# A change to a kernel

A Trainium2 kernel in raw Bass. Each change is traced through the code before it is run; then its result is given, and at the end why.

## The inputs

From the reference program:

~~~python
D_MODEL = 1024
BATCH = 1
SEQ = 256
DEPTH = 2
CHUNK = 64
N_MEM = 256
NORM_EPS = 1e-6
NEG_BIG = -1e30
GATE_CLIP = 60.0
MIX_WIDTH = D_MODEL
POOL_WIDTH = MIX_WIDTH // 2
POOL_WINDOWS = (2, 4, 8, 16)
POOL_GROUPS = len(POOL_WINDOWS)
POOL_GROUP_DIM = POOL_WIDTH // POOL_GROUPS
REC_WIDTH = MIX_WIDTH - POOL_WIDTH
REC_EXPAND = 128
REC_HEADS = REC_WIDTH // REC_EXPAND
REC_HEAD_DIM = REC_WIDTH // REC_HEADS
ATT_HEADS = 16
ATT_HEAD_DIM = MIX_WIDTH // ATT_HEADS
BAND_CHUNKS = 8
BAND = (BAND_CHUNKS + 1) * CHUNK
REL_CLIP = 256
MEM_HEADS = 4
MEM_HEAD_DIM = D_MODEL // MEM_HEADS
FF_DIM = 4 * D_MODEL
N_EVEN = (DEPTH + 1) // 2
N_ODD = DEPTH // 2
N_A_LAYERS = DEPTH // 2
N_B_LAYERS = DEPTH - N_A_LAYERS
HEAD_DIM = 64
SB_HEADS = D_MODEL // HEAD_DIM
SWA_Q_HEADS = D_MODEL // HEAD_DIM
SWA_KV_HEADS = 4
SWA_GROUP = SWA_Q_HEADS // SWA_KV_HEADS
WINDOW = 128
Q_BLOCK = 128
D_FF = 2816
ROPE_THETA = 10000.0
RMS_EPS = 1e-6
FFN_RES_SCALE = 0.5
def setup_inputs(seed=0):
    out = dict(first_inputs(seed))
    for name, value in second_inputs(seed + 1).items():
        if name != "x":
            out[name + "_2"] = value
    return out
def setup_inputs(seed=0):
    import zlib
    import numpy as np
    out = dict(_drawn_inputs(seed))
    spreads = {}
    factors = {'rec_out_gain': 2.774,
     'rel_bias': 4.163,
     'ffn1_norm_2': 8.0,
     'mix_norm_2': 8.0,
     'ffn2_norm_2': 8.0,
     'kv_norm_2': 8.0,
     'swa_sinks_2': 200.0,
     'final_norm_2': 23.749}
    for name, (base, spread) in spreads.items():
        noise = np.random.default_rng([zlib.crc32(name.encode()), seed]).standard_normal(out[name].shape)
        drawn = base * np.exp(spread * noise) if base else spread * noise
        out[name] = __import__('jax').numpy.asarray(drawn.astype(out[name].dtype))
    for name, factor in factors.items():
        out[name] = (out[name] * factor).astype(out[name].dtype)
    return out
~~~

## The kernel

This version passes the check below. Parts that the changes do not touch are left out, as marked.

~~~python
from contextlib import ExitStack
import numpy as np
import concourse.bass as bass
from concourse import mybir
P = 128
S = 256
TB = S // P
D = 1024
KT = D // P
CH = 256
RAW = 3
RING = 3
AHEAD = RING - 1
EPS = 1e-6
# ... lines 15 to 17 left out
FF = 4096
DFF = 2816
LEVELS = (64, 32, 16, 8, 4, 2, 1)
# ... lines 21 to 29 stand in the diff
CONTEXTS_BEHIND = {6: (0,), 7: (1,), 9: (2,), 10: (3,), 11: (4,), 12: (5,), 13: (6, 7)}
class Counts:
    def __init__(self, norm, rms, xn, turned, x, y, chunk, copied, hid, hid_hi, up, head, ctx, rot, front, summed, added):
        self.norm, self.rms, self.xn, self.turned, self.x, self.y = norm, rms, xn, turned, x, y
        self.chunk, self.copied, self.added = chunk, copied, added
        self.hid, self.hid_hi, self.up, self.head, self.ctx, self.rot, self.front, self.summed = hid, hid_hi, up, head, ctx, rot, front, summed
def constants():
# ... lines 37 to 42 left out
    for m in LEVELS:
        half = (i // m) % 2
# ... lines 45 to 49 left out
        same = (i[:, None] // (2 * m)) == (i[None, :] // (2 * m))
# ... lines 51 to 71 left out
    half = 32
# ... lines 73 to 86 left out
def build(nc, a, out):
# ... lines 88 to 97 left out
    def sem(name):
        return ctx.enter_context(nc.semaphore(name))
    with ctx:
        raw = sb("raw", [P, RAW, 2048])
        w_hi = sb("w_hi", [P, RING, 2048], f32r)
        w_lo = sb("w_lo", [P, RING, 2048], f32r)
        x = sb("x", [P, TB, D])
        xn = sb("xn", [P, TB, D])
# ... lines 106 to 110 left out
        gain = sb("gain", [P, 2, D])
        ident = sb("ident", [P, P])
        zeros = sb("zeros", [P, 512], bf16)
        stat = sb("stat", [P, 8, 2 * N_NORMS])
        eps = sb("eps", [P, 3])
# ... lines 116 to 118 left out
        Y = ctx.enter_context(nc.psum_tensor("Y", [P, 4, 512], f32))
        C = ctx.enter_context(nc.psum_tensor("C", [P, 4, 512], f32))
        used = [0]
        def room(cols, start=None):
# ... lines 123 to 133 left out
        scores = room(3 * 4 * P)
# ... lines 135 to 146 left out
        pool_c = [both[0].rearrange(flat), fall[0]]
        pooled = both[1]
        mem_x = tiles(arena[:, 4 * TB * 512:4 * TB * 512 + TB * D], TB)
# ... lines 150 to 156 stand in the diff
        SEEN = 3 * P
        SINKED = SEEN + 2
        front = room(2 * SEEN + 4 * S)
        pr_all = room(3 * 2 * SINKED)
        pT_all = room(3 * 2 * S)
        bias = [front[:, 2 * SEEN + i * 2 * S:2 * SEEN + (i + 1) * 2 * S] for i in range(2)]
# ... lines 163 to 190 left out
        chunk_done = sem("chunk_done")
# ... lines 192 to 196 left out
        squared = sem("squared")
        guessed = sem("guessed")
        x_ready = sem("x_ready")
        xn_ready = sem("xn_ready")
# ... lines 201 to 207 stand in the diff
        gate_summed, up_summed = sem("gate_summed"), sem("up_summed")
        front_ready, front_turned, front_hi = sem("front_ready"), sem("front_turned"), sem("front_hi")
        hid_hi = sem("hid_hi")
        hid_lo = sem("hid_lo")
        act_seq = sem("act_seq")
        dve_seq = sem("dve_seq")
        tokens_in = [sem(f"tokens_in{b}") for b in range(TB)]
        mem_in, ident_in = sem("mem_in"), sem("ident_in")
        setup = sem("setup")
        out_done = sem("out_done")
# ... lines 218 to 298 left out
        gain_rows = [ng[0, 0], a["mem_norm_gain"], *(ng[0, i] for i in range(1, 6)), *(ng[1, i] for i in range(6)),
                     a["ffn1_norm_2"][0], a["mix_norm_2"][0], a["ffn2_norm_2"][0], a["kv_norm_2"],
                     a["ffn1_norm_2"][1], a["mix_norm_2"][1], a["ffn2_norm_2"][1], a["final_norm_2"]]
        net = [("norm", "at"), ("even_cols", even_cols, even_to), ("even",), ("rows", "w_out_ab", 0),
# ... lines 303 to 321 left out
        N_REL, N_GLU = FF // CH, DFF // CH
# ... lines 323 to 349 left out
        before, so_far = [], dict(norm=0, rms=0, xn=0, turned=0, x=0, y=0, chunk=0, copied=0, hid=0,
# ... lines 351 to 360 left out
        for s, at in before:
# ... lines 362 to 411 left out
        def _(sp):
            def load(src, slot, at, first=False):
                if not first:
                    sp.wait_ge(lo_split, at - RAW + 1)
                sp.dma_start(raw[:, slot, :].rearrange("p (k n) -> p k n", k=src.shape[1]), src) \
                    .then_inc(loaded[slot], 16)
            def load_halves(src, n):
# ... lines 419 to 425 stand in the diff
                n = at.chunk
                if s[0] in ("mem_att", "even_cols", "kv_cols", "meanwhile"):
                    for i, spec in enumerate(s[1]):
# ... lines 429 to 432 left out
                        if s[0] == "even_cols" and i == RAW:
                            sp.dma_start(mem_x, a["mem"][0].rearrange("(b p) d -> p b d", p=P)).then_inc(mem_in, 16)
# ... lines 435 to 447 left out
                elif s[0] == "relu_ff":
                    l, end = s[1], n + 2 * N_REL - 1
                    load(col("w_ff1", l, 0), n % RAW, n)
                    with nc.sync.Fori(0, (N_REL - 1) // 3) as t:
                        for j in range(3):
                            up, down = n + 1 + 2 * j, n + 2 + 2 * j
# ... lines 454 to 456 left out
                elif s[0] == "swiglu":
                    wi, wo, l, end = s[1] + "_w_in_2", s[1] + "_w_out_2", s[2], n + 3 * N_GLU - 1
                    load(col(wi, l, 0), n % RAW, n)
                    load(col(wi, l, N_GLU), (n + 1) % RAW, n + 1)
                    with nc.sync.Fori(0, (N_GLU - 1) // 2) as t:
                        for j in range(2):
                            gate = n + 2 + 3 * j
                            load(col(wi, l, j + 1, t * (2 * CH)), gate % RAW, t * 6 + gate)
                            load(col(wi, l, N_GLU + j + 1, t * (2 * CH)), (gate + 1) % RAW, t * 6 + (gate + 1))
# ... lines 466 to 483 stand in the diff
                for b, (first, end) in enumerate(blocks):
                    p = probs[k % 3][:, :, first:end]
                    share = a_stat[:, 2, 4 * k + b:4 * k + 4:2][:, :, None].broadcast_to([P, 2, end - first])
                    last = nc.gpsimd.tensor_tensor(p, p, share, ALU.mult)
                last.then_inc(probs_scaled, 2)
            for s, at in before:
                if s[0] == "even_cols":
                    pool.wait_ge(half_hi, HALVED)
                if s[0] in ("norm", "post", "even_cols", "meanwhile", "kv_cols") and s != ("norm", "same") and at.norm > 0:
                    for i in range(at.norm, at.norm + (2 if s[0] == "meanwhile" else 1)):
                        if i >= 2:
                            pool.wait_ge(*gain_done[i - 2])
                        pool.dma_start(gain[:, i % 2, :], gain_rows[i].partition_broadcast(P)).then_inc(gains_in[i % 2], 16)
                if s[0] == "even_cols":
                    pool.dma_start(lb, a["rec_lb_logits"][0].partition_broadcast(P)).then_inc(lb_in, 16)
                    pool.wait_ge(chunk_done, at.chunk + 2)
                    for i in range(2):
                        pool.dma_start(pool_c[i], a["pool"][:, i * 4 * S:(i + 1) * 4 * S]).then_inc(pool_in, 16)
                    pool.wait_ge(chunk_done, at.chunk + 4)
# ... lines 503 to 507 left out
                elif s[0] == "kv_cols":
                    pool.wait_ge(x_ready, at.x)
# ... lines 510 to 513 left out
                elif s[0] == "swa":
# ... lines 515 to 519 left out
                    pool.wait_ge(x_ready, at.x)
# ... lines 521 to 525 left out
                    def times_cos(c):
# ... lines 527 to 532 left out
                        nc.gpsimd.tensor_tensor(tiles(rot[0], 2), halves(qT, c), cos, ALU.mult).then_inc(by_cos, 1)
# ... lines 534 to 543 left out
                elif s[0] == "att" and s[1] == "band":
                    pool.wait_ge(x_ready, at.x)
                    for i in range(2):
                        nc.gpsimd.memset(tiles(bias[i], 2)[64:P, :, 192:S], NEG).then_inc(bias_masked, 1)
# ... lines 548 to 562 left out
                elif s[0] == "att":
                    pool.wait_ge(x_ready, at.x)
# ... lines 565 to 567 left out
                    nc.gpsimd.tensor_scalar(unseen_b[:], mask[:, 0:P], -1.0, -NEG, ALU.add, ALU.mult).then_inc(unseen_ready, 1)
                    nc.gpsimd.tensor_copy(ident_b[:], ident[:]).then_inc(unseen_ready, 1)
        @block.scalar
        def _(act):
            seq = [0]
            def again(ins):
                seq[0] += 1
                ins.then_inc(act_seq, 1)
                act.wait_ge(act_seq, seq[0])
            def exp_and_ln():
                nc.scalar.preload_act_table_set("natural_log_exp_and_others")
            def hi(n, t=None):
# ... lines 580 to 583 left out
                if n >= RING:
                    act.wait_ge(chunk_done, step(6, n - RING + 1))
                nc.scalar.activation(w_hi[:, n % RING, :], raw[:, n % RAW, :], ACT.Copy).then_inc(hi_split, 1)
            def hi_front(n):
                act.wait_ge(half_in[n], 16)
                nc.scalar.activation(w_hi[:, n, 0:1024], raw[:, n, 0:1024], ACT.Copy).then_inc(half_hi, 1)
            def hi_back(n):
                act.wait_ge(loaded[n], 16)
                nc.scalar.activation(w_hi[:, n, 1024:2048], raw[:, n, 1024:2048], ACT.Copy).then_inc(hi_split, 1)
            def guess(src, b, at, shift=0):
                j = 2 * at.rms + b
                nc.scalar.activation(xn[:, b, :], src, ACT.Square, accum_out=stat[:, 0, j:j + 1]).then_inc(squared, 1)
                act.wait_ge(squared, j + 1 + shift)
                ln = nc.scalar.activation(stat[:, 1, j:j + 1], stat[:, 0, j:j + 1], ACT.Ln, bias=eps[:, 1:2], scale=4.0 / D)
# ... lines 598 to 605 stand in the diff
                        act.wait_ge(mem_in, 16)
                    elif at.x == 0:
                        act.wait_ge(tokens_in[b], 16)
                    else:
                        act.wait_ge(x_ready, at.x - 1 + b)
                    guess(mem_x[:, b, :] if to == "mem" else x[:, b, :], b, at)
            def norm_hi(to, at, banks, blocks=range(TB)):
                for b in blocks:
                    for h in range(2):
                        act.wait_ge(xt_ready, at.turned + 2 * b + h + 1)
                        nc.scalar.activation((mem_h if to == "mem" else at_h)[:, 4 * h:4 * h + 4, b * P:(b + 1) * P],
                                             tiles(banks[:, 2 * b + h, :], 4), ACT.Copy).then_inc(at_hi, 1)
            def x_guess(b, at, shift=0):
                act.wait_ge(x_ready, at.x - 1 + b)
                guess(x[:, b, :], b, at, shift)
            def y_guess(b, at, shift=0):
                if b == 0:
                    act.wait_ge(y_ready, at.y)
                else:
# ... lines 625 to 631 stand in the diff
                norm_hi("at", then, C, [1])
            def post_ahead(at, then, banks, late):
                y_guess(0, at)
# ... lines 635 to 638 left out
                x_guess(0, then, -1)
# ... lines 640 to 658 left out
            def post(at, behind_rows):
# ... lines 660 to 663 left out
            def copied(i, specs, to, at):
                if specs[i][3] == "W":
                    if to[i] is not None:
                        first = (i - 1) % 4
                        act.wait_ge(chunk_done, at.chunk + i + 1)
                        nc.scalar.activation(to[i], C[:, first:first + 2, :], ACT.Copy).then_inc(cols_copied, 2)
                    return
                act.wait_ge(chunk_done, at.chunk + i + 1)
                if specs is not even_cols:
                    nc.scalar.activation(to[i], two_banks(i)[:, :, 0:S], ACT.Copy).then_inc(half_copied, 1)
# ... lines 674 to 677 left out
            def part_copied(i, kind, at):
                if i == 0:
                    return
                if i == 1:
                    act.wait_ge(chunk_done, at.chunk + 2)
                    for b in range(TB):
                        nc.scalar.activation(vt[:, b, 0:512], value_banks(kind)[b], ACT.Copy).then_inc(cols_copied, 1)
# ... lines 685 to 762 left out
            def swiglu(at):
                n = at.chunk
                def gate(j, t=None):
                    step = (lambda k, v: v) if t is None else (lambda k, v: t * k + v)
                    act.wait_ge(gate_summed, step(2, at.up + j))
                    nc.scalar.activation(relu[j % 2], total[0], ACT.Silu).then_inc(cols_copied, 1)
                hi(n + AHEAD)
                act.wait_ge(chunk_done, n + 1)
                nc.scalar.activation(relu[0], Y[:, 0, :], ACT.Silu).then_inc(cols_copied, 1)
                hi(n + 1 + AHEAD)
                def three(j, t=None):
                    b = n + 2 + 3 * j + AHEAD
                    hi(b, t)
                    gate(j + 1, t)
                    if j == 0:
                        front_out(at).then_inc(front_hi, 1)
                    hi(b + 1, t)
                    hi(b + 2, t)
                three(0)
                with nc.scalar.Fori(0, GLU_TURNS) as t:
                    for j in range(1, 3):
                        three(j, t)
                for j in range(1 + 2 * GLU_TURNS, N_GLU - 1):
                    three(j)
# ... lines 787 to 797 left out
            def mem_att(specs, to, at):
                n, h0 = at.chunk, at.head
                def mem_exps(i):
# ... lines 801 to 803 left out
                    for b in range(TB):
                        j = 2 * i + b
                        last = nc.scalar.activation(pr[i % 3][:, b * S:(b + 1) * S], mem_bank(i)[:, b * S:(b + 1) * S], ACT.Exp,
                                                    bias=a_stat[:, 0, j:j + 1], scale=0.0625, accum_out=a_stat[:, 1, j:j + 1])
# ... lines 808 to 833 left out
            def exps(kind, p, at):
# ... lines 835 to 840 left out
                for h in (2 * p, 2 * p + 1):
                    act.wait_ge(scores_scaled, h0 + h + 1)
                    for b, (first, end) in enumerate(SEEN_BLOCKS if kind == "band" else ((0, P + 1), (P + 1, SINKED))):
                        j = 2 * h + b
                        last = nc.scalar.activation(probs[p % 3][:, h % 2, first:end], seen[h % 4][:, first:end], ACT.Exp, scale=-1.0,
                                                    bias=a_stat[:, 0, j:j + 1], accum_out=a_stat[:, 1, j:j + 1])
# ... lines 847 to 924 left out
            def even_cols_(specs, to, at):
                f = f_t.rearrange(flat)
                for i in range(len(specs)):
# ... lines 928 to 953 left out
                    elif i == 8:
# ... lines 955 to 961 left out
                        for g in range(4):
                            last = nc.scalar.activation(hid_pairs[0][:, g, :], Y[:, 2 + g // 2, g % 2 * S:(g % 2 + 1) * S], ACT.Copy,
                                                        scale=pscale[:, g:g + 1])
# ... lines 965 to 1026 left out
        def _(dve):
            V = nc.vector
            seq = [0]
            def again(ins):
                seq[0] += 1
                ins.then_inc(dve_seq, 1)
                dve.wait_ge(dve_seq, seq[0])
            def lo(n, t=None):
# ... lines 1035 to 1037 left out
                V.tensor_tensor(w_lo[:, n % RING, :], raw[:, n % RAW, :], w_hi[:, n % RING, :].bitcast(f32),
                                ALU.subtract).then_inc(lo_split, 1)
            def lo_part(n, i):
                dve.wait_ge(hi_split, n + 1)
                cols = slice(i * 1024, (i + 1) * 1024)
                return V.tensor_tensor(w_lo[:, n % RING, cols], raw[:, n % RAW, cols], w_hi[:, n % RING, cols].bitcast(f32), ALU.subtract)
            def lo_front(n):
                dve.wait_ge(half_hi, n + 1)
                V.tensor_tensor(w_lo[:, n, 0:1024], raw[:, n, 0:1024], w_hi[:, n, 0:1024].bitcast(f32),
                                ALU.subtract).then_inc(half_lo, 1)
            def lo_back(n):
                dve.wait_ge(hi_split, n + 1)
                V.tensor_tensor(w_lo[:, n, 1024:2048], raw[:, n, 1024:2048], w_hi[:, n, 1024:2048].bitcast(f32),
                                ALU.subtract).then_inc(lo_split, 1)
            def newton(guess, mean, scratch):
                again(V.tensor_tensor(scratch[0], guess, guess, ALU.mult))
                again(V.tensor_tensor(scratch[0], scratch[0], mean, ALU.mult))
                again(V.tensor_scalar(scratch[1], scratch[0], -0.5, 1.5, ALU.mult, ALU.add))
                again(V.tensor_tensor(scratch[2], guess, scratch[1], ALU.mult))
            def rms(b, at, shift):
                j = 2 * at.rms + b
                guess, v4, part, r = (stat[:, k, j:j + 1] for k in (2, 3, 4, 6))
# ... lines 1060 to 1065 stand in the diff
                    dve.wait_ge(first_gain_ready, 1)
                    by = Y[:, 0:2, :].rearrange(flat)
                else:
                    dve.wait_ge(gains_in[at.norm % 2], 16 * ((at.norm + 1) // 2))
                    by = gain[:, at.norm % 2, :]
                return V.scalar_tensor_tensor(xn[:, b, cols], src[:, cols], stat[:, 6, j:j + 1], by[:, cols], ALU.mult, ALU.mult)
            def norm_scale(to, at, blocks=range(TB), shift=0, parts=1):
                for b in blocks:
# ... lines 1074 to 1076 left out
                    for i in range(parts):
                        cols = slice(i * D // parts, (i + 1) * D // parts)
                        scaled(src, b, at, to == "same", cols).then_inc(xn_ready, 2 // parts)
            def norm_lo(to, at, banks, blocks=range(TB), some=range(2)):
                h, l = (mem_h, mem_l) if to == "mem" else (at_h, at_l)
                for b in blocks:
                    for k in some:
                        dve.wait_ge(at_hi, at.turned + 2 * b + k + 1)
                        part = (slice(None), slice(4 * k, 4 * k + 4), slice(b * P, (b + 1) * P))
# ... lines 1086 to 1094 stand in the diff
                    norm_lo(to, at, C, [0], [1])
                    lo_back(0)
                    norm_lo(to, at, C, [1])
# ... lines 1098 to 1105 left out
            def post_add(b):
                V.tensor_tensor(x[:, b, :], x[:, b, :], xn[:, b, :], ALU.add).then_inc(x_ready, 1)
            def post(at, behind_lo=False):
# ... lines 1109 to 1113 left out
            def post_ahead(at, then, banks, late):
# ... lines 1115 to 1126 left out
                    lo_part(then.chunk - 1 + AHEAD, 1).then_inc(lo_split, 1)
                norm_lo("at", then, banks, [1])
                if late:
# ... lines 1130 to 1135 stand in the diff
                if doubled:
                    lo_part(then.chunk - 1 + AHEAD, 0)
                    norm_scale("at", then, [1], 0, 2)
                    norm_lo("at", then, C, [1])
                    lo_part(then.chunk - 1 + AHEAD, 1).then_inc(lo_split, 1)
                    return
                lo_part(then.chunk - 1 + AHEAD, 0)
# ... lines 1143 to 1148 stand in the diff
                for i in range(n):
                    if n == 2 and i == 1:
                        added(1, to, at)
# ... lines 1152 to 1159 left out
            def add(factor, at, blocks=range(TB)):
                for b in blocks:
                    if b == 0:
                        dve.wait_ge(y_ready, at.y)
                    else:
                        dve.wait_ge(chunk_done, at.chunk)
                    V.scalar_tensor_tensor(x[:, b, :], Y[:, 2 * b:2 * b + 2, :].rearrange(flat), factor, x[:, b, :],
                                           ALU.mult, ALU.add).then_inc(x_ready, 1)
            def cols(first, n, at):
                for i in range(first, n):
                    lo(at.chunk + i + AHEAD)
            def added(i, to, at):
                dve.wait_ge(half_copied, at.added + i + 1)
                V.tensor_tensor(to[i], two_banks(i)[:, :, S:2 * S], to[i], ALU.add).then_inc(cols_added, 1)
            def part_added(i, k, kind, at):
                dve.wait_ge(half_copied, at.added + 2 * (i - 2) + k + 1)
                to, parts, size = qkv_half(i, k, kind)
                V.scalar_tensor_tensor(to, parts[1], size, to, ALU.mult, ALU.add).then_inc(cols_added, 1)
            def front_out(at, turned_hi, count):
                dve.wait_ge(turned_hi, count)
                V.tensor_tensor(hid_l[:, 0, :], Y[:, 2, :], hid_h[:, 0, :].bitcast(f32), ALU.subtract).then_inc(hid_lo, 1)
            def relu_ff(at):
                n = at.chunk
                def units(j, t=None):
                    dve.wait_ge(chunk_done, n + 2 * j if t is None else t * 6 + (n + 2 * j))
                    V.reduce_sum(tiles(total[j % 3], 2), halves_of(j % 2), X).then_inc(up_summed, 1)
                    dve.wait_ge(hid_hi, at.hid_hi + j + 1 if t is None else t * 3 + (at.hid_hi + j + 1))
                    V.tensor_tensor(hid_l[:, j % 3, :], full[j % 3], hid_h[:, j % 3, :].bitcast(f32),
                                    ALU.subtract).then_inc(hid_lo, 1)
                def last_sum(k):
# ... lines 1190 to 1192 left out
                    else:
                        dve.wait_ge(chunk_done, n + 2 * j)
                    V.reduce_sum(total[j % 3][:, k * S:(k + 1) * S], half_of_pair(j % 2, k), X).then_inc(up_summed, 1)
                def last_lo(k):
                    j, part = N_REL - 1, slice(k * S, (k + 1) * S)
                    dve.wait_ge(hid_hi, at.hid_hi + j + k + 1)
                    V.tensor_tensor(hid_l[:, j % 3, part], full[j % 3][:, part], hid_h[:, j % 3, part].bitcast(f32),
                                    ALU.subtract).then_inc(hid_lo, 1)
# ... lines 1201 to 1220 left out
            def swiglu(at):
                n = at.chunk
                def units(j, t=None):
                    step = (lambda k, v: v) if t is None else (lambda k, v: t * k + v)
                    dve.wait_ge(chunk_done, step(6, n + 3 * j + 1))
                    V.reduce_sum(tiles(total[1], 2), halves_of(1), X).then_inc(up_summed, 1)
                    dve.wait_ge(cols_copied, step(2, at.copied + j + 1))
                    dve.wait_ge(up_summed, step(2, at.summed + j))
                    up = total[1]
                    V.tensor_tensor(full[j % 2], up, relu[j % 2], ALU.mult)
                    V.tensor_tensor(hid_h[:, j % 2, :], up, relu[j % 2], ALU.mult).then_inc(up_used, 1)
                    dve.wait_ge(up_used, step(2, at.up + j))
                    V.tensor_tensor(hid_l[:, j % 2, :], full[j % 2], hid_h[:, j % 2, :].bitcast(f32),
                                    ALU.subtract).then_inc(hid_lo, 1)
                lo(n + AHEAD)
                lo(n + 1 + AHEAD)
                dve.wait_ge(chunk_done, n + 2)
                dve.wait_ge(cols_copied, at.copied + 1)
                V.tensor_tensor(full[0], Y[:, 1, :], relu[0], ALU.mult).then_inc(front_ready, 1)
                def gate(j, t=None):
                    step = (lambda k, v: v) if t is None else (lambda k, v: t * k + v)
                    dve.wait_ge(chunk_done, step(6, n + 3 * j))
                    if j >= 2:
                        dve.wait_ge(cols_copied, step(2, at.copied + j))
                    V.reduce_sum(tiles(total[0], 2), halves_of(0), X).then_inc(gate_summed, 1)
                def three(j, t=None):
                    b = n + 2 + 3 * j + AHEAD
                    lo(b, t)
                    gate(j + 1, t)
                    if j == 0:
                        front_out(at, front_hi, at.up // (N_GLU - 1) + 1)
                    lo(b + 1, t)
                    units(j + 1, t)
                    lo(b + 2, t)
                three(0)
                with nc.vector.Fori(0, GLU_TURNS) as t:
                    for j in range(1, 3):
                        three(j, t)
                for j in range(1 + 2 * GLU_TURNS, N_GLU - 1):
                    three(j)
# ... lines 1261 to 1504 left out
            def even(at):
                dve.wait_ge(chunk_done, at.chunk)
                V.tensor_copy(v_t, C[:, 0:2, :]).then_inc(v_copied, 1)
                dve.wait_ge(decays_hi, 1)
                V.tensor_tensor(f_l, tiles(f_t.rearrange(flat), 4), f_h.bitcast(f32), ALU.subtract).then_inc(decays_lo, 1)
                for l in range(2 + len(LEVELS)):
                    if l < 1 + len(LEVELS):
# ... lines 1512 to 1518 left out
                        V.tensor_tensor(by_half(both[l % 2], 1), by_half(q_d, 1), by_half(decay, 1), ALU.mult).then_inc(level_both, 1)
# ... lines 1520 to 1542 left out
                again(V.tensor_scalar(h_stat[:, 3, :], h_stat[:, 0, :], 1.0 / P, EPS, ALU.mult, ALU.add))
                newton(h_stat[:, 2, :], h_stat[:, 3, :], [h_stat[:, k, :] for k in range(4, 7)])
                for b in range(TB):
                    r = h_stat[:, 6, 4 * b:4 * b + 4][:, :, None].broadcast_to([P, 4, P])
                    again(V.tensor_tensor(tiles(xn[:, b, 0:512], 4), tiles(C[:, 2 + b, :], 4), r, ALU.mult))
                    V.tensor_tensor(xn[:, b, 0:512], xn[:, b, 0:512], g_t[:, b, :], ALU.mult).then_inc(rec_normed, 1)
                for b in range(TB):
                    dve.wait_ge(rec_hi, b + 1)
                    part = (slice(None), slice(4, 8), slice(b * P, (b + 1) * P))
# ... lines 1552 to 1557 stand in the diff
                elif s == ("norm", "ahead"):
                    (last, last_at) = before[i - 1]
                    if last[0] == "post":
# ... lines 1561 to 1568 stand in the diff
                    post(at)
                elif s[0] == "add":
                    add(s[1], at)
# ... lines 1572 to 1592 left out
        def _(pe):
            mm = nc.tensor.matmul
            def split_ready(n, t=None):
                pe.wait_ge(lo_split, n + 1 if t is None else t * 6 + (n + 1))
            def front_part(n, h, l, b, to, split, passes=(0, 2, 1)):
                wh, wl = (w[:, n % RING, :].rearrange("p (k c) -> p k c", k=KT) for w in (w_hi, w_lo))
                part = slice(b * P, (b + 1) * P)
                for j in passes:
# ... lines 1601 to 1604 left out
                    for k in range(KT):
                        if j != 1 and k % 4 == 0:
                            pe.wait_ge(at_hi if j == 0 else at_lo, split + 2 * b + k // 4 + 1)
                        still, moving = ((h, wh), (h, wl), (l, wh))[j]
# ... lines 1609 to 1620 left out
            def pair_chunk(n, hl, pair, t=None, some=range(2)):
                wh, wl = (w[:, n % RING, :].rearrange("p (k c) -> p k c", k=KT) for w in (w_hi, w_lo))
# ... lines 1623 to 1648 left out
            def col_chunk(n, kind, h, l, bank, t=None, split=None, some=range(2)):
# ... lines 1650 to 1652 left out
                wh, wl = (w[:, n % RING, :].rearrange("p (k c) -> p k c", k=KT) for w in (w_hi, w_lo))
# ... lines 1654 to 1671 left out
            def two_chunk(n, hl, banks, turned=None, some=range(2)):
# ... lines 1673 to 1675 left out
                wh, wl = (w[:, n % RING, :].rearrange("p (k c) -> p k c", k=KT) for w in (w_hi, w_lo))
# ... lines 1677 to 1684 left out
            def two_block(n, hl, banks, b, split, some=range(2)):
                wh = w_hi[:, n % RING, :].rearrange("p (k c) -> p k c", k=KT)
# ... lines 1687 to 1694 left out
            def two_lo(n, hl, banks, some=range(2)):
                wl = w_lo[:, n % RING, :].rearrange("p (k c) -> p k c", k=KT)
# ... lines 1697 to 1702 left out
            def wide_chunk(n, h, l, banks, part):
                split_ready(n)
                wh, wl = (w[:, n % RING, :].rearrange("p (k c) -> p k c", k=4) for w in (w_hi, w_lo))
# ... lines 1706 to 1712 left out
            def wide_front(n, at, banks, turn):
                split = at.turned - 4
                def part(i, b, j):
                    wh, wl = (w[:, (n + i) % RING, :].rearrange("p (k c) -> p k c", k=4) for w in (w_hi, w_lo))
# ... lines 1717 to 1721 left out
                    for k in range(4):
                        tokens = (slice(None), 4 * i + k, slice(b * P, (b + 1) * P))
                        still, moving = ((at_h, wh), (at_h, wl), (at_l, wh))[j]
# ... lines 1725 to 1736 left out
            def col_halves(n, bank, at=None):
                wh, wl = (w[:, n, :].rearrange("p (k c) -> p k c", k=KT) for w in (w_hi, w_lo))
                for i in range(2):
                    part = slice(i * P, (i + 1) * P)
                    for step, (half, j) in enumerate(((0, 0), (1, 0), (0, 2), (0, 1), (1, 2), (1, 1))):
# ... lines 1742 to 1747 left out
                        for k in range(4 * half, 4 * half + 4):
                            still, moving = ((at_h, wh), (at_h, wl), (at_l, wh))[j]
# ... lines 1750 to 1752 left out
            def row_chunk(n, h, l, first, end, t=None, blocks=range(TB), parts=range(2)):
                split_ready(n, t)
                wh, wl = (w[:, n % RING, :].rearrange("p (k c) -> p k c", k=2) for w in (w_hi, w_lo))
# ... lines 1756 to 1766 left out
            def cols(specs, at, some=None):
# ... lines 1768 to 1837 left out
            def stay_warm(n):
                for _ in range(n):
                    mm(C[:, 3, :], zeros[:, 0:P], zeros[:], start=True, stop=True)
            def hidden(slot):
                return [[t[:, slot, k * S:(k + 1) * S] for k in range(2)] for t in (hid_h, hid_l)]
            def relu_ff(at, same):
# ... lines 1844 to 1846 left out
                def down(j, t=None, blocks=range(TB), parts=range(2)):
                    end = j == N_REL - 1
                    if end:
                        pe.wait_ge(hid_lo, at.hid + j + 1 + max(parts))
                    else:
                        pe.wait_ge(hid_lo, at.hid + j + 1 if t is None else t * 3 + (at.hid + j + 1))
                    row_chunk(n + 2 * N_REL - 1 if end else n + 2 * j + 2, *hidden(j % 3), t is None and j == 0, end, t, blocks, parts)
                split = at.turned - 4
                if same:
# ... lines 1856 to 1858 left out
                    last.then_inc(chunk_done, 1)
# ... lines 1860 to 1862 left out
                else:
# ... lines 1864 to 1866 left out
                    front_part(n, at_h, at_l, 1, front_bank, split, range(3)).then_inc(chunk_done, 1)
                    pair_block(n + 1, at_hl, 1, 1)
                    front_turn(at)
                    pair_lo(n + 1, at_hl, 1).then_inc(chunk_done, 1)
# ... lines 1871 to 1875 left out
                for j in range(1 + 3 * REL_TURNS, N_REL - 1):
                    if j < N_REL - 2:
                        up(j + 1)
                        down(j)
# ... lines 1880 to 1882 left out
                        last.then_inc(up_halved, 1)
                down(N_REL - 2, None, [0])
                down(N_REL - 1, None, [0], [0])
# ... lines 1886 to 1892 stand in the diff
                def gate_up(j, t=None):
                    if j >= 2:
                        pe.wait_ge(gate_summed, at.up + j - 1 if t is None else t * 2 + (at.up + j - 1))
                    pair_chunk(n + 3 * j - 1, hl, 0, t)
                    if j >= 2:
                        pe.wait_ge(up_summed, at.summed + j - 1 if t is None else t * 2 + (at.summed + j - 1))
                    pair_chunk(n + 3 * j, hl, 1, t)
                def down(j, t=None, blocks=range(TB), parts=range(2)):
                    pe.wait_ge(hid_lo, at.hid + j + 1 if t is None else t * 2 + (at.hid + j + 1))
                    end = j == N_GLU - 1
                    row_chunk(n + 3 * N_GLU - 1 if end else n + 3 * j + 4, *hidden(j % 2), t is None and j == 0, end, t, blocks, parts)
                split = at.turned - 4
                if same:
                    pe.wait_ge(cols_copied, at.copied)
                front_part(n, h, l, 0, Y[:, 0, :], split, range(3))
                if same:
                    rope_keys(at)
                front_part(n + 1, h, l, 0, Y[:, 1, :], split, (0, 2))
                if not same:
                    turn_block(1, at.xn, C)
                front_part(n + 1, h, l, 0, Y[:, 1, :], split, (1,))
                front_part(n, h, l, 1, Y[:, 0, :], split).then_inc(chunk_done, 1)
                front_part(n + 1, h, l, 1, Y[:, 1, :], split).then_inc(chunk_done, 1)
                pair_chunk(n + 2, hl, 0)
                front_turn(at)
                pair_chunk(n + 3, hl, 1)
                if at.rot > 0:
                    pe.wait_ge(rotated, at.rot)
                down(0)
                with nc.tensor.Fori(0, GLU_TURNS) as t:
                    for j in range(1, 3):
                        gate_up(j + 1, t)
                        down(j, t)
                for j in range(1 + 2 * GLU_TURNS, N_GLU - 1):
                    gate_up(j + 1)
                    if j < N_GLU - 2:
                        down(j)
                down(N_GLU - 2, None, [0])
# ... lines 1931 to 1937 stand in the diff
                h0 = at.head
                def mem_scores(i):
                    pe.wait_ge(cols_added, at.added + i + 1)
                    if i >= 2:
                        pe.wait_ge(probs_ready, h0 + i - 1)
                    for b in range(TB):
                        for k in range(2):
                            last = mm(mem_bank(i)[:, b * S:(b + 1) * S], qT[:, 2 * i + k, b * P:(b + 1) * P],
# ... lines 1946 to 1981 left out
            def scores(kind, p, at, bank):
# ... lines 1983 to 2213 left out
            def even(at):
# ... lines 2215 to 2277 left out
                def rec_turn(b):
                    pe.wait_ge(rec_normed, b + 1)
                    for h in range(4):
                        last = nc.tensor.transpose(C[:, b, h * P:(h + 1) * P], xn[:, b, h * P:(h + 1) * P], ident[:])
# ... lines 2282 to 2285 left out
                out_part(at, 1, [1])
                rec_turn(1)
                for b in range(TB):
# ... lines 2289 to 2302 stand in the diff
                    elif last[0] == "post":
                        stay_warm(WARM_MEM if after[0] == "relu_ff" else WARM_AHEAD)
                    blockwise = after[0] in ("relu_ff", "swiglu", "kv_cols", "att", "even_cols", "swa")
# ... lines 2306 to 2311 left out
                elif s[0] == "rows":
                    if s[1] != "w_out_ab":
                        rows(at, after[0] == "post")
                elif s[0] == "even_cols":
                    even_cols_(s[1], at)
# ... lines 2317 to 2323 stand in the diff
                    kv_cols_(at)
                elif s[0] == "att":
                    att(s[1], s[2], at)
# ... lines 2327 to 2344 left out
~~~

## The check

Each version is built for the chip and then run in the instruction-level simulator with its race detector on. The run must end, and the outputs must be finite and agree with the reference within bounds. A version can fail by a data race, a semaphore race, a deadlock, NaN or inf, wrong values, a read of memory that it has not written, or a refusal by the build. The simulator fills memory that was never written with NaN and refuses most reads of bytes that still belong to an earlier tile. The race detector takes semaphore waits and drains, with what follows from them, as order. Queue order serves between TensorE's matmuls and transposes, except in the row-tile case below; on another engine it does not order a compute instruction's write after an earlier compute instruction's read, whatever the distance. It also counts as data races, when nothing orders them, two engines on one PSUM bank and 32-partition quadrant, reads included; two matmuls from different row tiles of one tiling mode into one bank and quadrant; and two Pool instructions in which different Q7 cores both read or both write the same 16 partitions, the cores being counted from each operand's start partition. A wait on an engine's compute instruction covers its earlier compute instructions. Most reads of SBUF or PSUM bytes last written under another tensor's name are refused, padding included.

## Change 1, to the kernel above

~~~diff
--- before.py
+++ after.py
@@ -21,9 +21,10 @@
 POOL_WINDOWS = (2, 4, 8, 16)
 GATE_CLIP = 60.0
 N_NORMS = 24
-WARM_START, WARM_MEM, WARM_AHEAD, WARM_BLOCK = 4, 10, 11, 3
+WARM_FIRST, WARM_START, WARM_MEM, WARM_AHEAD, WARM_BLOCK = 3, 4, 10, 11, 3
 PAIRS = 8
 HALVED = 2
+BY_ACT = 640
 PARTS = ("v0", "v1", "q0", "k0", "q1", "k1", "q2", "k2", "q3", "k3", "v2", "v3")
 SCORES_BEHIND = {4: 0, 5: 1, 6: 2, 7: 3, 8: 4, 9: 5, 10: 6, 11: 7}
 TURNS_BEHIND = {5: 0, 6: 1, 7: 2, 8: 3, 9: 4, 10: 5, 11: 6, 12: 7}
@@ -150,7 +151,7 @@
         exp_f = k_d.rearrange(flat)
         soft_f = fall[1]
         key = scores[:, 0:TB * 512]
-        first_row, first_ones = scores[0:1, 0:D], scores[0:1, D:D + P]
+        first_rows, first_ones = scores[:, 0:D], scores[:, D:D + P]
         room(0, 0)
         qT, kT = (tiles(room(8 * S), 8) for _ in range(2))
         vt = tiles(room(TB * D), TB)
@@ -201,7 +202,10 @@
         xt_ready = sem("xt_ready")
         at_hi = sem("at_hi")
         at_lo = sem("at_lo")
+        zeros_set, first_rows_cleared = sem("zeros_set"), sem("first_rows_cleared")
         first_gain_in, first_ones_set, first_gain_ready = sem("first_gain_in"), sem("first_ones_set"), sem("first_gain_ready")
+        rest_squared = sem("rest_squared")
+        half_summed, x_half, last_r, last_scaled = sem("half_summed"), sem("x_half"), sem("last_r"), sem("last_scaled")
         half_in = [sem(f"half_in{i}") for i in range(HALVED)]
         half_hi, half_lo = sem("half_hi"), sem("half_lo")
         gains_in = [sem(f"gains_in{i}") for i in range(2)]
@@ -419,7 +423,7 @@
                 to = raw[:, n, :].rearrange("p (k n) -> p k n", k=KT)
                 sp.dma_start(to[:, 0:4, :], src[:, 0:4, :]).then_inc(half_in[n], 16)
                 sp.dma_start(to[:, 4:8, :], src[:, 4:8, :]).then_inc(loaded[n], 16)
-            sp.dma_start(first_row, gain_rows[0][None, :]).then_inc(first_gain_in, 16)
+            sp.dma_start(first_rows[P - 1:P, :], gain_rows[0][None, :]).then_inc(first_gain_in, 16)
             for b in range(TB):
                 sp.dma_start(x[:, b, :], a["x"][0, b * P:(b + 1) * P, :]).then_inc(tokens_in[b], 16)
             for s, at in before:
@@ -466,18 +470,17 @@
                             load(row(wo, l, j, t * (2 * CH)), (gate + 2) % RAW, t * 6 + (gate + 2))
                     load(row(wo, l, N_GLU - 1), end % RAW, end)
                 elif s == ("norm", "out"):
-                    for b in range(TB):
-                        for i in range(2):
-                            sp.wait_ge(xn_ready, 2 * (at.xn + b) + i + 1)
+                    for b, i, scaled_parts in ((0, 0, 1), (0, 1, 2), (1, 1, 3)):
+                            sp.wait_ge(xn_ready, 2 * at.xn + scaled_parts)
                             part = slice(i * 512, (i + 1) * 512)
                             sp.dma_start(out[0, b * P:(b + 1) * P, part], xn[:, b, part]).then_inc(out_done, 16)
             sp.wait_ge(out_done, 16 * 2 * TB)
         @block.gpsimd
         def _(pool):
+            nc.gpsimd.memset(first_ones, 1.0).then_inc(first_ones_set, 1)
             for i, factor in enumerate((1, 4, -4)):
-                nc.gpsimd.memset(eps[:, i:i + 1], factor * EPS)
-            nc.gpsimd.memset(zeros[:], 0.0).then_inc(setup, 1)
-            nc.gpsimd.memset(first_ones, 1.0).then_inc(first_ones_set, 1)
+                last = nc.gpsimd.memset(eps[:, i:i + 1], factor * EPS)
+            last.then_inc(setup, 1)
             pool.dma_start(ident[:], a["ident"]).then_inc(ident_in, 16)
             def scale(k, share_no, probs, blocks):
                 pool.wait_ge(shares_ready, share_no)
@@ -598,8 +601,42 @@
                 nc.scalar.activation(stat[:, 3, j:j + 1], stat[:, 0, j:j + 1], ACT.Identity, bias=eps[:, 2:3], scale=-4.0 / D)
                 again(ln)
                 nc.scalar.activation(stat[:, 2, j:j + 1], stat[:, 1, j:j + 1], ACT.Exp, scale=-0.5).then_inc(guessed, 1)
+            shared = [0]
+            def shared_guess(b, at):
+                j = 2 * at.rms + b
+                shared[0] += 1
+                if at.x == 0:
+                    act.wait_ge(tokens_in[b], 16)
+                else:
+                    act.wait_ge(x_ready, at.x - 1 + b)
+                nc.scalar.activation(xn[:, b, 0:BY_ACT], x[:, b, 0:BY_ACT], ACT.Square, accum_out=stat[:, 0, j:j + 1]).then_inc(squared, 1)
+                act.wait_ge(squared, j + 1)
+                act.wait_ge(rest_squared, shared[0])
+                again(nc.scalar.activation(stat[:, 1, j:j + 1], stat[:, 0, j:j + 1], ACT.Ln, bias=stat[:, 5, j:j + 1], scale=4.0 / D))
+                nc.scalar.activation(stat[:, 2, j:j + 1], stat[:, 1, j:j + 1], ACT.Exp, scale=-0.5).then_inc(guessed, 1)
+            def last_guess(at):
+                j, low, high = 2 * at.rms + 1, slice(0, 512), slice(512, D)
+                act.wait_ge(x_half, 1)
+                nc.scalar.activation(xn[:, 1, low], x[:, 1, low], ACT.Square, accum_out=stat[:, 0, j:j + 1]).then_inc(squared, 1)
+                act.wait_ge(squared, j + 1)
+                again(nc.scalar.activation(stat[:, 5, j:j + 1], stat[:, 0, j:j + 1], ACT.Identity, bias=eps[:, 1:2], scale=4.0 / D))
+                act.wait_ge(x_ready, at.x)
+                nc.scalar.activation(xn[:, 1, high], x[:, 1, high], ACT.Square, accum_out=stat[:, 7, j:j + 1]).then_inc(squared, 1)
+                act.wait_ge(squared, j + 2)
+                again(nc.scalar.activation(stat[:, 1, j:j + 1], stat[:, 7, j:j + 1], ACT.Ln, bias=stat[:, 5, j:j + 1], scale=4.0 / D))
+                nc.scalar.activation(stat[:, 2, j:j + 1], stat[:, 1, j:j + 1], ACT.Exp, scale=-0.5).then_inc(guessed, 1)
+                act.wait_ge(last_r, 2)
+                nc.scalar.activation(xn[:, 1, low], xn[:, 1, low], ACT.Copy, scale=stat[:, 6, j:j + 1]).then_inc(last_scaled, 1)
+                act.wait_ge(last_scaled, 1)
+                act.dma_start(out[0, P:2 * P, low], xn[:, 1, low]).then_inc(out_done, 16)
             def norm_guess(to, at, behind_rows=False):
                 for b in range(TB):
+                    if at.x == 0 and to == "at" and b == 0:
+                        shared_guess(0, at)
+                        continue
+                    if to == "out" and b == 1:
+                        last_guess(at)
+                        continue
                     if behind_rows and b == 1:
                         hi(at.chunk - 1 + AHEAD)
                     if to == "mem":
@@ -625,7 +662,7 @@
                     act.wait_ge(chunk_done, at.chunk)
                 guess(Y[:, 2 * b:2 * b + 2, :], b, at, shift)
             def add_ahead(then):
-                x_guess(0, then)
+                shared_guess(0, then)
                 hi(then.chunk - 1 + AHEAD)
                 norm_hi("at", then, C, [0])
                 x_guess(1, then)
@@ -1060,6 +1097,21 @@
                 dve.wait_ge(guessed, j + 1 + shift)
                 again(V.scalar_tensor_tensor(part, guess, v4, guess, ALU.mult, ALU.mult))
                 again(V.scalar_tensor_tensor(r, part, 3.0, guess, ALU.add, ALU.mult))
+            def shared_square(b, at):
+                j, rest = 2 * at.rms + b, x[:, b, BY_ACT:D]
+                if at.x == 0:
+                    dve.wait_ge(tokens_in[b], 16)
+                else:
+                    dve.wait_ge(x_ready, at.x - 1 + b)
+                again(V.tensor_tensor_reduce(out=xn[:, b, BY_ACT:D], in0=rest, in1=rest, scale=1.0, scalar=0.0,
+                                             op0=ALU.mult, op1=ALU.add, accum_out=stat[:, 7, j:j + 1]))
+                V.tensor_scalar(stat[:, 5, j:j + 1], stat[:, 7, j:j + 1], 4.0 / D, 4 * EPS, ALU.mult, ALU.add).then_inc(rest_squared, 1)
+            def shared_mean(b, at):
+                j = 2 * at.rms + b
+                dve.wait_ge(squared, j + 1)
+                dve.wait_ge(rest_squared, 1)
+                again(V.scalar_tensor_tensor(stat[:, 3, j:j + 1], stat[:, 0, j:j + 1], -4.0 / D, stat[:, 5, j:j + 1],
+                                             ALU.mult, ALU.subtract))
             def scaled(src, b, at, same=False, cols=slice(0, D)):
                 j = 2 * at.rms + b - 2 * same
                 if at.norm == 0:
@@ -1086,9 +1138,10 @@
                         V.tensor_tensor(l[part], tiles(banks[:, 2 * b + k, :], 4), h[part].bitcast(f32),
                                         ALU.subtract).then_inc(at_lo, 1)
             def norm(to, at):
+                if at.chunk == 0:
+                    shared_square(0, at)
+                    shared_mean(0, at)
                 norm_scale(to, at, parts=2)
-                if to == "out":
-                    return
                 if at.chunk == 0:
                     norm_lo(to, at, C, [0], [0])
                     lo_front(0)
@@ -1130,6 +1183,8 @@
                     lo(then.chunk - 1 + AHEAD)
             def add_ahead(factor, at, then, doubled):
                 add(factor, at, [0])
+                shared_square(0, then)
+                shared_mean(0, then)
                 norm_scale("at", then, [0], 0, 2)
                 add(factor, at, [1])
                 norm_lo("at", then, C, [0])
@@ -1143,6 +1198,28 @@
                 norm_scale("at", then, [1], 0, 2)
                 lo_part(then.chunk - 1 + AHEAD, 1).then_inc(lo_split, 1)
                 norm_lo("at", then, C, [1])
+            def add_last(factor, at, then):
+                j, low, high = 2 * then.rms + 1, slice(0, 512), slice(512, D)
+                guess, v4, part, r = (stat[:, k, j:j + 1] for k in (2, 3, 4, 6))
+                by = gain[:, then.norm % 2, :]
+                add(factor, at, [0])
+                dve.wait_ge(half_summed, 1)
+                V.scalar_tensor_tensor(x[:, 1, low], Y[:, 2, :], factor, x[:, 1, low], ALU.mult, ALU.add).then_inc(x_half, 1)
+                rms(0, then, 0)
+                scaled(x[:, 0, :], 0, then, cols=low).then_inc(xn_ready, 1)
+                dve.wait_ge(chunk_done, at.chunk)
+                V.scalar_tensor_tensor(x[:, 1, high], Y[:, 3, :], factor, x[:, 1, high], ALU.mult, ALU.add).then_inc(x_ready, 1)
+                scaled(x[:, 0, :], 0, then, cols=high).then_inc(xn_ready, 1)
+                dve.wait_ge(x_half, 1)
+                dve.wait_ge(squared, j + 1)
+                V.tensor_tensor(xn[:, 1, low], x[:, 1, low], by[:, low], ALU.mult).then_inc(last_r, 1)
+                dve.wait_ge(squared, j + 2)
+                again(V.scalar_tensor_tensor(v4, stat[:, 7, j:j + 1], -4.0 / D, stat[:, 5, j:j + 1], ALU.mult, ALU.subtract))
+                dve.wait_ge(guessed, j + 1)
+                again(V.scalar_tensor_tensor(part, guess, v4, guess, ALU.mult, ALU.mult))
+                V.scalar_tensor_tensor(r, part, 3.0, guess, ALU.add, ALU.mult).then_inc(last_r, 1)
+                dve.wait_ge(last_r, 2)
+                scaled(x[:, 1, :], 1, then, cols=high).then_inc(xn_ready, 1)
             def meanwhile(specs, to, at):
                 then, n = behind_post(at), len(specs)
                 post(at, True)
@@ -1552,6 +1629,8 @@
                     V.tensor_tensor(at_l[part], tiles(C[:, b, :], 4), at_h[part].bitcast(f32), ALU.subtract).then_inc(rec_lo, 1)
                     if b == 0:
                         lo(at.chunk + 1 + AHEAD)
+            V.memset(zeros[:], 0.0).then_inc(zeros_set, 1)
+            V.memset(first_rows[0:P - 1, :], 0.0).then_inc(first_rows_cleared, 1)
             for i, (s, at) in enumerate(before):
                 if s == ("norm", "same"):
                     rope_keys(at)
@@ -1561,8 +1640,10 @@
                         post_ahead(last_at, at, Y if net[i + 1][0] == "relu_ff" else C, net[i - 2][0] == "rows")
                     else:
                         add_ahead(last[1], last_at, at, net[i + 1][0] == "swa")
-                elif s[0] in ("post", "add") and net[i + 1] == ("norm", "ahead"):
+                elif s[0] in ("post", "add") and net[i + 1][0] == "norm":
                     continue
+                elif s == ("norm", "out"):
+                    add_last(before[i - 1][0][1], before[i - 1][1], at)
                 elif s[0] == "norm":
                     norm(s[1], at)
                 elif s[0] == "post":
@@ -1886,7 +1967,15 @@
                 down(N_REL - 1, None, [0], [1])
                 down(N_REL - 2, None, [1])
                 down(N_REL - 1, None, [1])
-            def swiglu(at, same):
+            def last_rows(n, h, l):
+                wh, wl = (w[:, n % RING, :].rearrange("p (k c) -> p k c", k=2) for w in (w_hi, w_lo))
+                for half, done in ((0, half_summed), (1, chunk_done)):
+                    for k in range(2):
+                        for still, moving, j in ((h[k], wh, 0), (h[k], wl, 1), (l[k], wh, 2)):
+                            last = mm(Y[:, 2 + half, :], still[:, P:2 * P], moving[:, k, half * 512:(half + 1) * 512],
+                                      start=False, stop=k == 1 and j == 2)
+                    last.then_inc(done, 1)
+            def swiglu(at, same, final):
                 n = at.chunk
                 h, l = (mem_h, mem_l) if same else (at_h, at_l)
                 hl = mem_hl if same else at_hl
@@ -1931,7 +2020,10 @@
                 down(N_GLU - 2, None, [1], [0])
                 down(N_GLU - 1, None, [0])
                 down(N_GLU - 2, None, [1], [1])
-                down(N_GLU - 1, None, [1])
+                if final:
+                    last_rows(n + 3 * N_GLU - 1, *hidden((N_GLU - 1) % 2))
+                else:
+                    down(N_GLU - 1, None, [1])
             def half_of(t, h):
                 return t[64 * (h % 2):64 * (h % 2) + 64, h // 2, :]
             def mem_att(specs, at):
@@ -2289,14 +2381,16 @@
                     pe.wait_ge(rec_lo, b + 1)
                     for r in (2, 3):
                         out_part(at, r, [b])
-            pe.wait_ge(setup, 1)
+            pe.wait_ge(zeros_set, 1)
             for (s, at), last, after in zip(before, [None] + net, net[1:] + [None]):
                 if s[0] == "norm" and s[1] not in ("out", "same"):
                     if last is None:
+                        stay_warm(WARM_FIRST)
                         pe.wait_ge(first_ones_set, 1)
+                        pe.wait_ge(first_rows_cleared, 1)
                         pe.wait_ge(first_gain_in, 16)
                         for k in range(2):
-                            gained = mm(Y[:, k, :], first_ones, first_row[:, k * 512:(k + 1) * 512], start=True, stop=True)
+                            gained = mm(Y[:, k, :], first_ones, first_rows[:, k * 512:(k + 1) * 512], start=True, stop=True)
                         gained.then_inc(first_gain_ready, 1)
                         stay_warm(WARM_START)
                         pe.wait_ge(ident_in, 16)
@@ -2317,7 +2411,7 @@
                 elif s[0] == "relu_ff":
                     relu_ff(at, last[0] == "meanwhile")
                 elif s[0] == "swiglu":
-                    swiglu(at, last == ("norm", "same"))
+                    swiglu(at, last == ("norm", "same"), s == before[-3][0])
                 elif s[0] == "swa":
                     swa(at)
                 elif s[0] == "kv_cols":
~~~

### Trace

1. The hunks in order:
- Constants: `WARM_FIRST = 3` and `BY_ACT = 640`.
- `first_rows, first_ones` become 128-partition views of `scores`.
- New semaphores: `zeros_set`, `first_rows_cleared`, `rest_squared`, `half_summed`, `x_half`, `last_r`, `last_scaled`.
- SP: the gain row lands in partition 127; the output stores of the last norm become three, at `xn_ready` counts +1, +2, +3.
- Pool: `first_ones` memset first; the `eps` memsets carry `setup`; `zeros` leaves Pool.
- ACT: `shared_guess` (`xn` columns 0:640, `stat` rows 0, 1, 2), `last_guess` (rows 0, 5, 7, 1, 2, and a store on its queue), the dispatch in `norm_guess`, and `add_ahead`.
- DVE: `shared_square` (`xn` 640:1024, `stat` rows 7 and 5), `shared_mean` (row 3), calls in `norm` and `add_ahead`, new `add_last`, two memsets, dispatch.
- PE: `last_rows` on Y banks 2 and 3, the `final` flag, the wait on `zeros_set`, extra warm-up, a 128-row gain matmul.

2. The first gain matmul. Does every one of its 128 contraction rows have defined data? Rows 0 to 126 come from `V.memset(first_rows[0:P - 1, :], 0.0)`, row 127 from the SP DMA, and ones on all rows from the Pool memset. PE waits `first_rows_cleared` 1, `first_gain_in` 16 and `first_ones_set` 1. The sum is 127 zeros plus the gain row, so the value is unchanged. The DVE memset starts at partition 0 and covers 127; the DMA writes only partition 127, so they are disjoint.

3. `zeros`. The readers shown are the warm-up matmuls; PE waits `zeros_set` 1 before the first. DVE performs that memset. Their output goes to C bank 3, and the gain matmul to Y 0 and 1.

4. `eps`. The third memset carries `setup`; a wait on an engine's compute instruction covers its earlier compute instructions. The ACT wait on `setup` is in left-out lines; nothing printed changes its value of 1.

5. First `shared_guess` and `shared_square`, with `at.x == 0`, `at.rms` giving j. ACT writes `xn[:, 0, 0:640]`, DVE writes `xn[:, 0, 640:1024]`: disjoint. ACT puts the partial sum in `stat[:, 0, j]`. DVE puts its sum in `stat[:, 7, j]` under `again`, then writes `stat[:, 5, j]` as 4/D times the sum plus 4 EPS, incrementing `rest_squared` to 1. ACT waits `rest_squared` `shared[0]` = 1 before using row 5 as bias. In `shared_mean`, DVE waits `squared` j+1 and `rest_squared` 1. The latter is its own `tensor_scalar`, so row 5 is ordered before the read. The result is -(4·mean + 4·EPS), the same as the old Identity result. Newton's step through `rms` then has v4 from row 3 and waits `guessed`. This first use closes.

6. The later uses, in DVE `add_ahead`: `add(factor, at, [0])`, `shared_square(0, then)`, `shared_mean(0, then)`. The second call of `shared_square` again does `again(V.tensor_tensor_reduce(...))`. It then issues `V.tensor_scalar(stat[:, 5, j:j + 1], ...).then_inc(rest_squared, 1)`, which brings the semaphore from 1 to 2. ACT waits `act.wait_ge(rest_squared, shared[0])` with `shared[0]` = 2, correctly counted. DVE's `shared_mean`, however, holds the constant `dve.wait_ge(rest_squared, 1)`. That value was reached in the first norm, so the wait passes at once.

7. Does another wait order the new row 5 write before the read `V.scalar_tensor_tensor(stat[:, 3, j:j + 1], stat[:, 0, j:j + 1], -4.0 / D, stat[:, 5, j:j + 1], ...)`? The only other wait is `dve.wait_ge(squared, j + 1)`. ACT's increment comes from `activation(xn[:, b, 0:BY_ACT], ..., ACT.Square, ...).then_inc(squared, 1)`, issued after a wait on `x_ready` alone. ACT waits on `rest_squared` only after that increment. So `squared` at j+1 carries `add`'s completion but nothing about the `tensor_scalar`. The `again` on the reduce covers only the instructions before the write. No DVE instruction lies between writer and reader.

8. Is queue order enough on this engine? The check grants queue order between TensorE's matmuls and transposes, except in the row-tile case, and otherwise takes semaphore waits and drains. The Trainium skill's VectorE page says that the per-op DRAIN does not make a same-engine read after write safe, and that a `[P,1]` statistic from `tensor_reduce` used as the next op's per-partition scalar operand was read stale in every trial. The writer and reader of `stat[:, 5, j]` are thus unordered.

9. Does this path run? The dispatch for `("norm", "ahead")` takes `add_ahead(last[1], last_at, at, net[i + 1][0] == "swa")` whenever the preceding entry is not a post. The list of `net` is partly left out, so no entry of that kind is printed. But the doubled branch exists for a norm ahead of `swa`, and ACT's counter `shared` only makes sense with more than one use. The adds with a factor feed such norms.

10. `add_last`. The `half_summed` wait is met by `last_rows` after bank 2; PE goes on to bank 3 while DVE reads bank 2, separate banks. `x_half` 1 releases ACT's low Square, giving `squared` j+1. DVE then overwrites `xn[:, 1, low]`, after the Square. Row 5 and row 7 are read after `squared` j+2, whose Square follows ACT's `again` on row 5. `last_r` reaches 2 before both the ACT Copy and the high `scaled`. ACT's in-place Copy needs `last_r` 2, which covers the product by gain.

11. The end of the last norm. SP takes block 0 low at +1, high at +2, block 1 high at +3; ACT stores block 1 low after `last_scaled` 1. Four stores give 64 = `16 * 2 * TB`. No cycle: DVE needs `squared` j+2, which ACT reaches from `x_ready` `at.x`, incremented by DVE's high add beforehand. ACT's `last_r` wait comes after `guessed`, which DVE needs first.

12. `last_rows` keeps the operand pairs h·wh, h·wl, l·wh on partitions 0 to 127, N = 512 per bank, accumulating with `start=False`. The preceding `down(N_GLU - 1, None, [0])` has already waited on `hid_lo` and, through `row_chunk`, on the split. Nothing fails there.

13. Weighing: the riskiest of the other changes (the final norm, the gain matmul) close on printed waits. The unclosed place is `shared_mean`'s constant wait of 1, stale from the second shared norm on. Every increment of `rest_squared` comes from DVE's own `tensor_scalar`, and DVE already waited for the value 1 in the first norm, so this is missing ordering between a write and a read of `stat[:, 5, j]`, rather than an ambiguous increment. The race detector is expected to report it at the first `add_ahead`, before any wrong value could be compared.

Verdict before the run: it fails with a data race (chance of passing: 6 in 100).

### Result

The version failed with a data race.

~~~text
RaceCondition: Single-core race (core 0)
READ(stat) without proper synchronization with prior op WRITE(stat) which is DVE instruction #666, but this READ is only synchronized with DVE instructions through #665.
Prior Instruction I-4070 : DVE TensorScalarPtr wait:S[dve_seq]>=92 out=[dt.float32@stat_set+268:[[384, 128], [1, 1]]] in=[dt.float32@stat_set+364:[[384, 128], [1, 1]], 0.00390625, 0.000004] op0=AluOpType.mult reverse0=False op1=AluOpType.add reverse1=False apply_transpose=False is_tensor_scalar_addr=False is_scalar_tensor_tensor=False is_tensor_tensor_scan=False negate_second_output=False  update:S[rest_squared]++1
Current Instruction I-4073 : DVE TensorScalarPtr wait:S[rest_squared]>=1 out=[dt.float32@stat_set+172:[[384, 128], [1, 1]]] in=[dt.float32@stat_set+28:[[384, 128], [1, 1]], -0.00390625, dt.float32@stat_set+268:[[384, 128], [1, 1]]] op0=AluOpType.mult reverse0=False op1=AluOpType.subtract reverse1=False apply_transpose=False is_tensor_scalar_addr=False is_scalar_tensor_tensor=True is_tensor_tensor_scan=False negate_second_output=False  update:S[dve_seq]++1
~~~

## Trying a fix

Steps 6 to 8 found it: I-4070, DVE #666, writes row 5 of `stat` at `j` = 28 (268 = 5·48 + 28), while I-4073's `rest_squared` >= 1 is stale. `shared_mean` must wait for the running count, kept on DVE as `shared` is on ACT.

~~~diff
--- before.py
+++ after.py
@@ -1098,6 +1098,8 @@
                 again(V.scalar_tensor_tensor(part, guess, v4, guess, ALU.mult, ALU.mult))
                 again(V.scalar_tensor_tensor(r, part, 3.0, guess, ALU.add, ALU.mult))
+            rest_count = [0]
             def shared_square(b, at):
                 j, rest = 2 * at.rms + b, x[:, b, BY_ACT:D]
+                rest_count[0] += 1
                 if at.x == 0:
                     dve.wait_ge(tokens_in[b], 16)
@@ -1110,5 +1112,5 @@
                 j = 2 * at.rms + b
                 dve.wait_ge(squared, j + 1)
-                dve.wait_ge(rest_squared, 1)
+                dve.wait_ge(rest_squared, rest_count[0])
                 again(V.scalar_tensor_tensor(stat[:, 3, j:j + 1], stat[:, 0, j:j + 1], -4.0 / D, stat[:, 5, j:j + 1],
                                              ALU.mult, ALU.subtract))
~~~

Each `shared_square` raises the Python count and issues one increment, so the following `shared_mean` waits for exactly its own row 5 write; no loop replays these lines. The increment is already issued ahead of the wait and depends on nothing behind it, so no deadlock arises. The remaining risk is a second fault in `add_last` or `last_guess`, which the first report came before. Their printed waits close, but `row_chunk` and the `y_ready` increment are left out. Chance of passing: 87 in 100.

The patched version passed the check.

The run confirms the cause: with the count in the wait the race is gone, and no second fault showed. It bears out the forecast on `add_last` and `last_guess` for the check alone; the patched version was not run on a chip. The patch cures the fault. It orders one read after the write it uses and gives up no part of the change. ACT's wait on `rest_squared`, the other one printed, already counted with `shared[0]`.

## Why change 1 failed

The rule comes from the check's text: on VectorE queue order does not order a write before the next instruction's read, so that order has to follow from semaphore waits or drains, and a wait for a count that an earlier call already reached gives no order after the later call's write. Before the change ACT wrote row 3 itself, ahead of the `Exp` that raises `guessed`, and DVE waited for `guessed` in `rms`. On a chip a stale row 5 could be read; ACT's Square over 640 columns may delay the read long enough to hide this; not run.

The trace in hindsight. The verdict before the run was right, and for the true cause. Steps 6 to 8 decided it, and they hold. Step 9 rested partly on left-out `net` entries and on a guess from ACT's counter; the column that the try recounted, j = 28, settles that the path runs. Step 13's "first `add_ahead`" fits but is not named in the message. Step 4 left ACT's wait on `setup` unseen. The patched version keeps the final norm, the gain matmul and `last_rows` as they were, so those doubts close for the check.

To carry over. When a helper that increments a semaphore is called more than once, check that each wait meant for a later call's increment asks for a count that includes it, unless other waits or drains already give that order; this includes a wait on the same VectorE queue that guards a read after a write.
